# A change to a kernel

A Trainium2 kernel in raw Bass. Each change is traced through the code before it is run; then its result is given, and at the end why.

## The inputs

From the reference program:

~~~python
D_MODEL = 1024
BATCH = 1
SEQ = 1024
DEPTH = 1
CHUNK = 64
Q_BLOCK = 128
HEAD_DIM = 64
DA_HEADS = 4
DA_VDIM = 2 * HEAD_DIM
DA_QK_WIDTH = DA_HEADS * 2 * HEAD_DIM
DA_WIDTH = DA_HEADS * DA_VDIM
SB_HEADS = 8
SB_WIDTH = SB_HEADS * HEAD_DIM
MIX_WIDTH = DA_WIDTH + SB_WIDTH
IN_WIDTH = 2 * DA_QK_WIDTH + DA_WIDTH + 3 * SB_WIDTH
ROPE_THETA = 500000.0
ROPE_DIM = HEAD_DIM // 4
PEER_HEADS = 8
PEER_QDIM = 256
PEER_HALF = PEER_QDIM // 2
N_KEYS = 128
N_EXPERTS = N_KEYS * N_KEYS
PEER_TOPK = 16
PEER_TOKEN_BLOCK = 128
EPS = 1e-6
kernel_name = "hybrid_diffattn_stickbreaking_peer"
_drawn_inputs = setup_inputs
def setup_inputs(seed: int = 0) -> dict:
    key = jax.random.key(seed)
    ks = jax.random.split(key, 12)
    f32 = jnp.float32
    nrm = lambda k, shp, sc: jax.random.normal(k, shp, f32) * sc
    return {
        "x": nrm(ks[0], (BATCH, SEQ, D_MODEL), 1.0),
        "norm1_g": 1.0 + nrm(ks[1], (DEPTH, D_MODEL), 0.02),
        "w_in": nrm(ks[2], (DEPTH, D_MODEL, IN_WIDTH), D_MODEL ** -0.5),
        "da_qk_norm_g": 1.0 + nrm(ks[3], (DEPTH, 2, HEAD_DIM), 0.02),
        "da_lambda": nrm(ks[4], (DEPTH, 4, HEAD_DIM), 0.1),
        "da_subln_g": 1.0 + nrm(ks[5], (DEPTH, DA_VDIM), 0.02),
        "w_out": nrm(ks[6], (DEPTH, MIX_WIDTH, D_MODEL), MIX_WIDTH ** -0.5),
        "norm2_g": 1.0 + nrm(ks[7], (DEPTH, D_MODEL), 0.02),
        "peer_wq": nrm(ks[8], (DEPTH, D_MODEL, PEER_HEADS * PEER_QDIM), D_MODEL ** -0.5),
        "peer_keys": nrm(ks[9], (DEPTH, PEER_HEADS, 2, N_KEYS, PEER_HALF), PEER_HALF ** -0.5),
        "peer_u": nrm(ks[10], (DEPTH, N_EXPERTS, D_MODEL), D_MODEL ** -0.5),
        "peer_v": nrm(ks[11], (DEPTH, N_EXPERTS, D_MODEL), PEER_HEADS ** -0.5),
    }
def setup_inputs(seed=0):
    import zlib
    import numpy as np
    out = dict(_drawn_inputs(seed))
    spreads = {}
    factors = {'da_lambda': 126.824, 'da_subln_g': 2.898, 'norm2_g': 4.259}
    for name, (base, spread) in spreads.items():
        noise = np.random.default_rng([zlib.crc32(name.encode()), seed]).standard_normal(out[name].shape)
        drawn = base * np.exp(spread * noise) if base else spread * noise
        out[name] = __import__('jax').numpy.asarray(drawn.astype(out[name].dtype))
    for name, factor in factors.items():
        out[name] = (out[name] * factor).astype(out[name].dtype)
    return out
~~~

## The kernel

This version passes the check below. Parts that the changes do not touch are left out, as marked.

~~~python
import concourse.bass as bass
from concourse import mybir
from contextlib import ExitStack
F = mybir.dt.float32
R = mybir.dt.float32r
U32 = mybir.dt.uint32
ACT = mybir.ActivationFunctionType
ALU = mybir.AluOpType
AX = mybir.AxisListType
P = 128
T = 1024
D = 1024
C = D // P
TB = T // P
HALF = 512
PEER_HEADS = 8
K = 16
NK = 128
PICKS = PEER_HEADS * K
GB = 2
# ... lines 21 to 23 left out
def project(nc, a_hi, a_lo, ident, cos_d, sin_d, x_d, norm_g_d, w_d, qk_g_d, qT_d, kT_d, v_d):
    G = 6
    ITEMS = 8
    HD = 64
    NH = HALF // HD
    ROT = HD // 4 // 2
    with ExitStack() as c:
        def sb(name, shape, dt=F):
            return c.enter_context(nc.sbuf_tensor(name, shape, dt))
        def sem(name):
            return c.enter_context(nc.semaphore(name))
# ... lines 35 to 87 left out
        def _(sp):
# ... lines 89 to 106 left out
            sp.dma_start(gain[:, :], norm_g_d.unsqueeze(0).to_broadcast([P, D])).then_inc(small_in, 16)
            sp.dma_start(qk_gain[:, :, :], qk_g_d.unsqueeze(0).to_broadcast([P, 2, HD])).then_inc(small_in, 16)
# ... lines 109 to 126 left out
        def _(pool):
            pool.memset(neg_half[:, :], -0.5).then_inc(const_ok, 1)
            pool.wait_ge(const_ok, 1)
            def split_low(g, part):
                s = slice(2 * part, 2 * part + 2)
                pool.wait_ge(w_hi_ok, 4 * g + part + 1)
                pool.tensor_tensor(w_lo[:, g % 2, s], w_raw[:, s], w_hi[:, g % 2, s].bitcast(F),
                                   ALU.subtract).then_inc(w_lo_ok, 1)
# ... lines 135 to 150 left out
        def _(act):
            def split_high(g, part):
# ... lines 153 to 156 left out
                act.activation(w_hi[:, g % 2, s], w_raw[:, s], ACT.Copy).then_inc(w_hi_ok, 1)
            def take_block(tb):
                act.wait_ge(tr_ok, tb + 1)
                act.activation(a_hi[:, :, tb * P:(tb + 1) * P], tr_ps[:, tb % 2], ACT.Copy).then_inc(hi_ok, 1)
# ... lines 161 to 176 left out
            for g in range(G):
                for k in range(ITEMS):
# ... lines 179 to 185 left out
                    else:
                        slot = out_slot(stored)
                        act.wait_ge(pr_ok, n + 1)
                        act.activation(slot, pr_ps[:, n % 4], ACT.Copy,
                                       scale=HD ** -0.5 if g == 3 else 1.0).then_inc(st_ok, 1)
# ... lines 191 to 193 left out
                if g in (1, 2):
                    for pair in range(4):
                        for half in range(2):
                            slot = out_slot(stored)
                            act.wait_ge(qt_ok, 4 * (g - 1) + pair + 1)
                            act.activation(slot, tr_ps[:, pair % 2, 4 * half:4 * half + 4],
                                           ACT.Copy).then_inc(st_ok, 1)
                            stored += 1
        @block.vector
        def _(dve):
            def low(tb):
                dve.wait_ge(hi_ok, tb + 1)
                s = slice(tb * P, (tb + 1) * P)
                dve.tensor_tensor(a_lo[:, :, s], tr_ps[:, tb % 2], a_hi[:, :, s].bitcast(F),
                                  ALU.subtract).then_inc(lo_ok, 1)
# ... lines 209 to 214 left out
            for tb in range(TB + 1):
                if tb < TB:
                    dve.wait_ge(rstd_ok, tb + 1)
                    dve.scalar_tensor_tensor(out=x[:, tb % 4], in0=x[:, tb % 4], scalar=rstd[:, tb:tb + 1],
                                             in1=gain[:, :], op0=ALU.mult, op1=ALU.mult).then_inc(xs_ok, 1)
# ... lines 220 to 224 left out
            for g in range(2):
# ... lines 226 to 231 left out
                dve.tensor_scalar(qk_ss[:, g], qk_ss[:, g], 1.0 / HD, EPS, ALU.mult, ALU.add).then_inc(qvar_ok, 1)
                dve.wait_ge(qrstd_ok, g + 1)
                flat = qk[:, g].rearrange("p b (h d) -> p (b h) d", d=HD)
                dve.tensor_tensor(flat, flat, qk_rstd[:, g].rearrange("p b h -> p (b h)").unsqueeze(2)
                                  .to_broadcast([P, TB * NH, HD]), ALU.mult).then_inc(scaled, 1)
                dve.wait_ge(scaled, g + 1)
                dve.tensor_tensor(flat, flat, qk_gain[:, g].unsqueeze(1).to_broadcast([P, TB * NH, HD]),
                                  ALU.mult).then_inc(gained, 1)
                dve.wait_ge(gained, g + 1)
                for part in range(2):
# ... lines 242 to 253 left out
                    dve.tensor_tensor(t[3], q1, si, ALU.mult).then_inc(rot_mul, 1)
# ... lines 255 to 258 left out
        def _(pe):
# ... lines 260 to 266 left out
            def item(g, k):
# ... lines 268 to 273 left out
                if g in (3, 4):
                    wide = slice((k % 2) * HALF, (k % 2) * HALF + HALF)
# ... lines 276 to 302 left out
def route(nc, a_hi, a_lo, x_first, ident, x_d, w_out_d, norm_g_d, wq_d, keysT_d, h_d, score_d):
# ... lines 304 to 306 left out
    with ExitStack() as c:
        def sb(name, shape, dt=F):
            return c.enter_context(nc.sbuf_tensor(name, shape, dt))
        def sem(name):
            return c.enter_context(nc.semaphore(name))
# ... lines 312 to 352 left out
        def _(sp):
# ... lines 354 to 366 left out
            sp.dma_start(gain[:, :], norm_g_d.unsqueeze(0).to_broadcast([P, D])).then_inc(small_in, 16)
# ... lines 368 to 387 left out
        def _(pool):
            pool.memset(neg_half[:, :], -0.5).then_inc(const_ok, 1)
            pool.wait_ge(const_ok, 1)
            def split_low(g):
                for part in range(4):
                    s = slice(2 * part, 2 * part + 2)
                    pool.wait_ge(w_hi_ok, g)
                    pool.tensor_tensor(w_lo[:, g % 2, s], w_raw[:, s], w_hi[:, g % 2, s].bitcast(F),
                                       ALU.subtract).then_inc(w_lo_ok, 1)
            for part in (0, 2):
                s = slice(2 * part, 2 * part + 2)
                pool.wait_ge(first_hi, part + 1)
                pool.tensor_tensor(w_lo[:, 0, s], w_raw[:, s], w_hi[:, 0, s].bitcast(F),
                                   ALU.subtract).then_inc(first_lo[part], 1)
# ... lines 402 to 411 left out
        def _(act):
            def split_high(g):
# ... lines 414 to 416 left out
                act.activation(w_hi[:, g % 2], w_raw[:, :, :], ACT.Copy).then_inc(w_hi_ok, 1)
# ... lines 418 to 423 left out
            def take_block(tb):
                act.wait_ge(tr_ok, tb + 1)
                act.activation(a_hi[:, :, tb * P:(tb + 1) * P], tr_ps[:, :, :], ACT.Copy).then_inc(hi_ok, 1)
            for part in range(4):
                s = slice(2 * part, 2 * part + 2)
                act.wait_ge(first_in[part], 16)
                act.activation(w_hi[:, 0, s], w_raw[:, s], ACT.Copy).then_inc(first_hi, 1)
# ... lines 431 to 438 left out
            for n in range(SCORED):
# ... lines 440 to 442 left out
                act.activation(qT[:, n % 2], pr_ps[:, n % 4], ACT.Copy).then_inc(q_ok, 1)
# ... lines 444 to 446 left out
        def _(dve):
# ... lines 448 to 456 left out
            def scale(tb):
                dve.wait_ge(rstd_ok, tb + 1)
                dve.scalar_tensor_tensor(out=x_first[:, tb] if tb < GB else xs[:, tb % 2], in0=h[:, tb],
                                         scalar=rstd[:, tb:tb + 1], in1=gain[:, :], op0=ALU.mult,
                                         op1=ALU.mult).then_inc(xs_ok, 1)
            def low(tb):
                dve.wait_ge(hi_ok, tb + 1)
                s = slice(tb * P, (tb + 1) * P)
                dve.tensor_tensor(a_lo[:, :, s], tr_ps[:, :, :], a_hi[:, :, s].bitcast(F),
                                  ALU.subtract).then_inc(lo_ok, 1)
            for part in (1, 3):
                s = slice(2 * part, 2 * part + 2)
                dve.wait_ge(first_hi, part + 1)
                dve.tensor_tensor(w_lo[:, 0, s], w_raw[:, s], w_hi[:, 0, s].bitcast(F),
                                  ALU.subtract).then_inc(first_lo[part], 1)
# ... lines 472 to 475 left out
            for tb in range(TB + 2):
                if tb < TB:
                    add(1, tb)
                if 1 <= tb <= TB:
                    mean(tb - 1)
                    scale(tb - 1)
# ... lines 482 to 489 left out
        def _(pe):
# ... lines 491 to 510 left out
            def query_item(n):
# ... lines 512 to 514 left out
                wide = slice((k % 2) * HALF, (k % 2) * HALF + HALF)
                cols = slice(k // 2 * P, k // 2 * P + P)
                passes = [(w[:, g % 2, ch, cols], a[:, ch, wide]) for ch in range(C)
# ... lines 518 to 546 left out
def hidden(nc, x_hi, x_lo, x_first, iota, iota16, ident, uT_d, u_d, score_d, hid_d, gate_d, pick_v, pick_act,
           blocks=TB):
    H = PEER_HEADS
    SLOTS = 16
    TOK = P // SLOTS
    BATCH = TOK // 2
    STAGE = 64
    PER = STAGE // TOK
# ... lines 555 to 557 left out
    W = TD // 2
    NO_GATES = GB * SLOTS
    LAG = (SLOTS // 2, SLOTS)
    with ExitStack() as c:
        def sb(name, shape, dt=F):
            return c.enter_context(nc.sbuf_tensor(name, shape, dt))
        def sem(name):
            return c.enter_context(nc.semaphore(name))
        u_raw = sb("u_raw", [P, C, P])
        u_hi = sb("u_hi", [P, 2, C, P], R)
# ... lines 568 to 577 stand in the diff
        top_ix = sb("top_ix", [P, H, 2, K], U32)
        top_ixf = sb("top_ixf", [P, H, 2, K])
        best = sb("best", [P, H, K])
        pick = sb("pick", [P, H, K], U32)
        pick_part = sb("pick_part", [P, 2, H, K], U32)
        pick_partf = top.rearrange("p h c k -> p c h k")
        expert = sb("expert", [P, 2, H, K])
        share = sb("share", [P, H, K])
# ... lines 586 to 597 stand in the diff
        turn_ps = c.enter_context(nc.psum_tensor("turn_ps", [P, 4, P], F))
        score_in = sem("score_in")
        u_in = sem("u_in")
        u_hi_ok = sem("u_hi_ok")
        u_lo_ok = sem("u_lo_ok")
# ... lines 603 to 611 stand in the diff
        ranked = sem("ranked")
        looked = sem("looked")
# ... lines 614 to 620 stand in the diff
        late_dotted = [sem("late_dotted0"), sem("late_dotted1")]
        pick_gelu = sem("pick_gelu")
        block = c.enter_context(nc.Block())
        def late(g):
            return score[:, g * PEER_HEADS:(g + 1) * PEER_HEADS].rearrange("p h n -> p (h n)")
        def late_picks(s):
            return [(g, s * LAG[g] // SLOTS) for g in range(GB) if s * LAG[g] % SLOTS == 0]
        @block.sync
        def _(sp):
            def load_u(j):
                sp.dma_start(u_raw[:, :, :], uT_d[bass.ds(j, 1)].rearrange("o p c i -> p (o c) i"))\
                    .then_inc(u_in, 16)
            def load_scores(tb):
                sp.dma_start(score[:, :, :],
                             score_d[bass.ds(tb, 1)].rearrange("o t (h n) -> t (o h) n", n=NK))\
                    .then_inc(score_in, 16)
            def store_gates(tb, s, n):
                cols = slice(n * NK // PARTS, (n + 1) * NK // PARTS)
                sp.wait_ge(gate_ok, (tb - GB) * SLOTS + s + PER)
                sp.dma_start(gate_d[bass.ds(2 * (tb - GB) + s // PER, 1), :, cols].rearrange("o i j t -> i (o j) t"),
                             stage[:, s // PER, cols]).then_inc(stage_out[s // PER], 16)
            def body(tb, phase, ahead, last):
                for s in range(SLOTS):
                    j = tb * SLOTS + s
                    if not (last and s >= SLOTS - 2):
                        sp.wait_ge(u_lo_ok, j + 2)
                        load_u(j + 2)
                    if phase == 0 and s == 7:
                        sp.wait_ge(looked, LOOKS)
                        load_scores(1)
                    if phase == 1 and s == 0:
                        sp.wait_ge(looked, LOOKS * 2)
                        load_scores(2)
                    if s == 15 and ahead and phase:
                        sp.wait_ge(looked, LOOKS * (tb + 2))
                        load_scores(tb + 2)
                    sp.wait_ge(hid_ok, j + 1)
                    sp.dma_start(hid_d[bass.ds(j, 1)].rearrange("o i t -> i (o t)"),
                                 hid[:, s % 2]).then_inc(hid_out[s % 2], 16)
                    if s % PER < PARTS and s >= PER and phase >= GB:
                        store_gates(tb, 0, s % PER)
                    elif s < PARTS and phase > GB:
                        store_gates(tb - 1, PER, s)
# ... lines 664 to 667 left out
            for tb in range(GB + 1):
                body(tb, tb, True, False)
            with sp.Fori(GB + 1, blocks - 2) as tb:
                body(tb, GB + 1, True, False)
            body(blocks - 2, GB + 1, False, False)
            body(blocks - 1, GB + 1, False, True)
            for n in range(PARTS):
                store_gates(blocks - 1, PER, n)
            for s in range(2):
                sp.wait_ge(hid_out[s], 16 * blocks * SLOTS // 2)
                sp.wait_ge(stage_out[s], 16 * PARTS * (blocks - GB))
        @block.scalar
        def _(act):
            def exponents(tb):
                act.wait_ge(ranked, RANKS * tb + 10)
                act.activation(share[:, :, :], share[:, :, :], ACT.Exp).then_inc(exped, 1)
            def round_u(j, s, first):
                act.wait_ge(u_in, 16 * (j + 1))
# ... lines 686 to 701 stand in the diff
                    if not (last and s == SLOTS - 1):
                        round_u(j + 1, (s + 1) % 2, phase == 0 and s == 0)
                    if phase == 0 and s == 6:
# ... lines 705 to 712 stand in the diff
                    act.activation(hid[:, s % 2].rearrange("p (h n) -> p h n", h=2),
                                   hid_ps[:, s % 2, :, 0:W], ACT.Gelu).then_inc(hid_ok, 1)
                    if phase < GB:
                        continue
                    if phase > GB and s % PER == 0:
                        act.wait_ge(stage_out[s // PER], 16 * PARTS * (tb - GB))
                    act.wait_ge(gate_mm, j - NO_GATES + 1)
                    t0 = (s % PER) * TOK
                    act.activation(stage[:, s // PER, :, t0:t0 + TOK].rearrange("p j t -> p t j"),
                                   gate_ps[:, :, :], ACT.Copy).then_inc(gate_ok, 1)
            round_u(0, 0, True)
            for tb in range(GB + 1):
                body(tb, tb, False)
            with act.Fori(GB + 1, blocks - 1) as tb:
                body(tb, GB + 1, False)
            body(blocks - 1, GB + 1, True)
            for g in range(GB):
                act.wait_ge(dotted[g], PICKS - LAG[g])
                act.wait_ge(late_dotted[g], LAG[g])
            act.activation(pick_act[:, :, :], pick_act[:, :, :], ACT.Gelu).then_inc(pick_gelu, 1)
        @block.gpsimd
        def _(pool):
            def low_u(j, s):
# ... lines 736 to 744 stand in the diff
                    pool.wait_ge(late_dotted[g], n)
                else:
                    pool.wait_ge(looked, LOOKS * blocks)
                k = PICKS - LAG[g] + n
# ... lines 749 to 802 stand in the diff
            def keys_first_values(tb):
                reached(score_in, 16 * (tb + 1))
                for h, half in streams:
                    last = dve.max(top[:, h, half, 0:8], score[:, 2 * h + half])
                last.then_inc(ranked, 1)
            def keys_first_indices(tb):
                reached(ranked, RANKS * tb + 1)
# ... lines 810 to 828 left out
            def pair_sums(tb):
                reached(ranked, RANKS * tb + 5)
                dve.tensor_copy(top_ixf[:, :, :, :], top_ix[:, :, :, :])
                dve.tensor_tensor(cand[:, :, :, :], top[:, :, 0].unsqueeze(3).to_broadcast([P, H, K, K]),
                                  top[:, :, 1].unsqueeze(2).to_broadcast([P, H, K, K]),
# ... lines 834 to 851 left out
            def pairs_second(tb):
# ... lines 853 to 855 left out
                last.then_inc(tables, 1)
                dve.wait_ge(tables, TABLES * tb + 1)
                dve.tensor_tensor(share[:, :, :], best[:, :, :],
                                  best[:, :, 0:1].to_broadcast([P, H, K]), ALU.subtract).then_inc(ranked, 1)
# ... lines 860 to 869 left out
            def sum_shares(tb):
                dve.wait_ge(exped, tb + 1)
                dve.tensor_reduce(total[:, 0], share[:, :, :], AX.X, ALU.add).then_inc(looked, 1)
                dve.wait_ge(looked, LOOKS * tb + 7)
                dve.reciprocal(total[:, 1], total[:, 0]).then_inc(tables, 1)
                dve.wait_ge(tables, TABLES * tb + 2)
                dve.tensor_tensor(share[:, :, :], share[:, :, :],
                                  total[:, 1].unsqueeze(2).to_broadcast([P, H, K]), ALU.mult).then_inc(looked, 1)
            def look_equal(tb, half):
# ... lines 879 to 882 left out
                dve.tensor_tensor(cand[:, :, :, :], pick_partf[:, half].unsqueeze(3).to_broadcast([P, H, K, K]),
                                  iota16[:, :].unsqueeze(1).unsqueeze(1).to_broadcast([P, H, K, K]),
                                  ALU.is_equal).then_inc(looked, 1)
            def look_times(tb, half):
                dve.wait_ge(looked, LOOKS * tb + 3 * half + 1)
                dve.tensor_tensor(cand[:, :, :, :], cand[:, :, :, :],
                                  top_ixf[:, :, half].unsqueeze(2).to_broadcast([P, H, K, K]),
                                  ALU.mult).then_inc(looked, 1)
# ... lines 891 to 909 stand in the diff
                if s == 1:
                    keys_first_indices(tb)
                if s == 2:
                    keys_take_out(tb)
                if s == 3:
                    keys_second_values(tb)
# ... lines 916 to 940 left out
                    sum_shares(tb)
            def flat(t):
                return t.rearrange("p h k -> p (h k)")
            def keep_picks(g):
                dve.wait_ge(looked, LOOKS * (g + 1))
                dve.scalar_tensor_tensor(out=pick_u[:, g], in0=flat(expert[:, 0]), scalar=float(NK),
# ... lines 947 to 965 stand in the diff
                dve.scalar_tensor_tensor(out=late(g), in0=late(g), scalar=1.0, in1=x_first[:, g],
                                         op0=ALU.mult, op1=ALU.mult,
                                         accum_out=pick_act[:, g, k:k + 1]).then_inc(late_dotted[g], 1)
            def body(tb, phase, last):
# ... lines 970 to 983 stand in the diff
                    if not last:
                        rank(tb + 1, s)
                if phase == 0:
                    keep_picks(1)
                elif not last:
                    read_tables(tb + 1, phase == 1)
            for s in range(SLOTS):
                rank(0, s)
            keep_picks(0)
            for tb in range(GB + 1):
                body(tb, tb, False)
            with dve.Fori(GB + 1, blocks - 1) as tb:
# ... lines 996 to 1002 stand in the diff
            dve.tensor_tensor(pick_act[:, :, :], pick_act[:, :, :], pick_share[:, :, :], ALU.mult)
        @block.tensor
        def _(pe):
            def turn(tb):
                pe.wait_ge(looked, LOOKS * (tb + 1))
                for n, src in enumerate((expert[:, 0], expert[:, 1], share[:, :, :])):
                    last = pe.transpose(turn_ps[:, n], src.rearrange("p h k -> p (h k)"), ident[:, :])
                last.then_inc(turned, 1)
            def body(tb, phase, last):
                for s in range(SLOTS):
                    j = tb * SLOTS + s
                    pe.wait_ge(u_lo_ok, j + 1)
                    if not (phase == 0 and s < 2):
                        pe.wait_ge(hid_ok, j - 1)
                    n = 0
                    for ch in range(C):
                        for w, x in ((u_hi, x_hi), (u_hi, x_lo), (u_lo, x_hi)):
                            for half in range(2):
                                mm = pe.matmul(hid_ps[:, s % 2, half, 0:W], w[:, s % 2, ch],
                                               x[:, ch, GB * P + half * W:GB * P + (half + 1) * W],
                                               start=n == 0, stop=n == 3 * C - 1)
                            n += 1
                    mm.then_inc(hid_mm, 1)
                    if s == 15 and phase and not last:
                        turn(tb + 1)
                    if phase < GB:
# ... lines 1029 to 1041 stand in the diff
            with pe.Fori(GB + 1, blocks - 1) as tb:
                body(tb, GB + 1, False)
            body(blocks - 1, GB + 1, True)
def attend(nc, ident, mask_da_d, mask_sb_d, mix_hi, mix_lo, lam_d, sub_g_d, qT_d, kT_d, v_d):
    HEADS_A = 4
    HEADS_B = 8
    HD = 64
# ... lines 1049 to 1052 left out
    SCALE = HD ** -0.5
    LAMBDA_INIT = 0.8 - 0.6
    PER = 4
# ... lines 1056 to 1062 left out
    with ExitStack() as c:
        def sb(name, shape, dt=F):
            return c.enter_context(nc.sbuf_tensor(name, shape, dt))
        def sem(name):
            return c.enter_context(nc.semaphore(name))
        mask_raw = sb("mask_raw", [P, 2, P])
        mask = sb("mask", [P, 2, P], R)
        unit = sb("unit", [P, P], R)
# ... lines 1071 to 1093 left out
        s_ps = c.enter_context(nc.psum_tensor("s_ps", [P, 2, T], F))
        wT_ps = c.enter_context(nc.psum_tensor("wT_ps", [P, 2, PER, P], F))
        o_ps = c.enter_context(nc.psum_tensor("o_ps", [P, HALF], F))
        oT_ps = c.enter_context(nc.psum_tensor("oT_ps", [P, HALF], F))
# ... lines 1098 to 1148 left out
        def _(sp):
# ... lines 1150 to 1155 left out
            sp.dma_start(lam[:, :, :], lam_d.unsqueeze(0).to_broadcast([P, 4, HD])).then_inc(small_in, 16)
            sp.dma_start(sub_g[:, :], sub_g_d.unsqueeze(0).to_broadcast([P, P])).then_inc(small_in, 16)
# ... lines 1158 to 1166 left out
        def _(pool):
            pool.memset(half_neg[:, :], -0.5).then_inc(setup, 1)
            pool.wait_ge(setup, 1)
            for h in range(HEADS_A):
# ... lines 1171 to 1173 left out
                pool.tensor_tensor(osq[:, :, :], o[:, h % 2], o[:, h % 2], ALU.mult).then_inc(sq_ok, 1)
# ... lines 1175 to 1177 left out
        def _(act):
            def exps(u):
                h, i = units[u]
                for part in range(2):
# ... lines 1182 to 1185 left out
                    act.activation(prob[:, u % 3, part, 0:(i + 1) * P], s_ps[:, m % 2, 0:(i + 1) * P], ACT.Exp,
                                   scale=SCALE, bias=npeak[:, m % 4:m % 4 + 1],
                                   accum_out=zsum[:, u % 4, part:part + 1]).then_inc(p_ok, 1)
            def take_pieces(u):
                h, i = units[u]
                for n, blocks in enumerate(pieces(i)):
# ... lines 1192 to 1195 left out
                    act.activation(wT[:, at % 4, 0:len(blocks)], wT_ps[:, at % 2, 0:len(blocks)],
                                   ACT.Copy).then_inc(wT_ok, 1)
            def mix_high(h, half):
                act.wait_ge(oT_ok, 2 * h + half + 1)
                act.activation(mix_hi[:, h, half * HALF:(half + 1) * HALF], oT_ps[:, :],
                               ACT.Copy).then_inc(hi_ok, 1)
# ... lines 1202 to 1214 left out
            def softplus_part(n):
# ... lines 1216 to 1222 left out
                act.activation(soft[:, n % 2, w], soft[:, n % 2, w], ACT.Exp, scale=-1.0).then_inc(e_ok, 1)
# ... lines 1224 to 1230 left out
            def mix_high_b(k):
# ... lines 1232 to 1234 left out
                act.activation(mix_hi[rows, 4 + h // 2, half * HALF:(half + 1) * HALF], o_half(k)[rows, :],
                               ACT.Copy).then_inc(hib_ok, 1)
# ... lines 1237 to 1244 left out
        def _(dve):
            def peaks(u):
                h, i = units[u]
                for part in range(2):
# ... lines 1249 to 1255 left out
                    dve.tensor_scalar(npeak[:, m % 4:m % 4 + 1], peak[:, m % 4:m % 4 + 1], -SCALE, None,
                                      ALU.mult).then_inc(npeak_ok, 1)
            def combine_parts(u):
# ... lines 1259 to 1265 left out
                dve.scalar_tensor_tensor(out=ratio[:, u % 4:u % 4 + 1], in0=zsum[:, u % 4, 0:1],
                                         scalar=neg_lam[:, 0:1], in1=zinv[:, u % 4, 1:2],
                                         op0=ALU.mult, op1=ALU.mult).then_inc(ratio_ok, 1)
                dve.wait_ge(ratio_ok, u + 1)
                dve.scalar_tensor_tensor(out=prob[:, u % 3, 0, w], in0=prob[:, u % 3, 1, w],
                                         scalar=ratio[:, u % 4:u % 4 + 1], in1=prob[:, u % 3, 0, w],
                                         op0=ALU.mult, op1=ALU.add).then_inc(w_ok, 1)
            def output(u):
# ... lines 1274 to 1277 left out
                dve.tensor_scalar(o[:, h % 2, i], o_ps[:, 0:P], zinv[:, u % 4, 0:1], None,
                                  ALU.mult).then_inc(o_ok, 1)
            def mean_square(h):
# ... lines 1281 to 1285 left out
                dve.tensor_scalar(var[:, 0], var[:, 0], 1.0 / P, EPS, ALU.mult, ALU.add).then_inc(var_ok, 1)
            def normed(h):
                dve.wait_ge(rstd_ok, h + 1)
                dve.tensor_tensor(o[:, h % 2], o[:, h % 2], var[:, 1].unsqueeze(2).to_broadcast([P, TB, P]),
                                  ALU.mult).then_inc(on_ok, 1)
                dve.wait_ge(on_ok, 2 * h + 1)
                dve.tensor_tensor(o[:, h % 2], o[:, h % 2], sub_g[:, :].unsqueeze(1).to_broadcast([P, TB, P]),
                                  ALU.mult).then_inc(on_ok, 1)
            def mix_low(h, half):
                s = slice(half * HALF, (half + 1) * HALF)
                dve.wait_ge(hi_ok, 2 * h + half + 1)
                dve.tensor_tensor(mix_lo[:, h, s], oT_ps[:, :], mix_hi[:, h, s].bitcast(F),
                                  ALU.subtract).then_inc(lo_ok, 1)
# ... lines 1299 to 1303 left out
            dve.tensor_tensor(lam_prod[:, :, :], lam[:, 0:4:2], lam[:, 1:4:2], ALU.mult).then_inc(lam_ok, 1)
# ... lines 1305 to 1307 left out
            dve.tensor_tensor(neg_lam[:, :], lam_exp[:, 1:2], lam_exp[:, 0:1], ALU.subtract).then_inc(lam_ok, 1)
# ... lines 1309 to 1329 left out
            def logs(n):
# ... lines 1331 to 1338 left out
                dve.tensor_tensor_scan(logw[:, n % 2, w][:, ::-1], ones[:, w], soft[:, n % 2, w][:, ::-1],
                                       0.0, ALU.mult, ALU.subtract).then_inc(scan_ok, 1)
# ... lines 1341 to 1343 left out
            def take_pieces_b(n):
                h, i = units_b[n]
                for m, blocks in enumerate(pieces(i)):
# ... lines 1347 to 1352 left out
                    dve.tensor_copy(wT[:, at % 4, 0:len(blocks)],
                                    wT_ps[:, at % 2, 0:len(blocks)]).then_inc(wTb_ok, 1)
            def mix_low_b(k):
# ... lines 1356 to 1359 left out
                dve.tensor_tensor(mix_lo[rows, 4 + h // 2, s], o_half(k)[rows, :],
                                  mix_hi[rows, 4 + h // 2, s].bitcast(F), ALU.subtract).then_inc(lob_ok, 1)
# ... lines 1362 to 1463 left out
def weigh(nc, v_d, hid_d, gate_d, h_d, pick_v, pick_act, out_d):
# ... lines 1465 to 1468 left out
    PICK = PICKS // GROUPS
    PAIRS = GROUPS // 2
    BANKS = 4
    with ExitStack() as c:
        def sb(name, shape, dt=F):
            return c.enter_context(nc.sbuf_tensor(name, shape, dt))
        def sem(name):
            return c.enter_context(nc.semaphore(name))
# ... lines 1477 to 1484 left out
        pick_now = sb("pick_now4", [P, 2, GB, PICK], U32)
# ... lines 1486 to 1497 left out
        pick_ok = sem("pick_ok4")
# ... lines 1499 to 1503 left out
        def _(sp):
# ... lines 1505 to 1521 left out
            for tb in list(range(GB, TB)) + list(range(GB)):
                if tb >= GB:
                    sp.wait_ge(added, DENSE * (GROUPS - 1) + tb - GB + 1)
                else:
                    sp.wait_ge(picked[tb], PICKS)
# ... lines 1527 to 1529 left out
        def _(act):
            def high(p, s, first):
# ... lines 1532 to 1535 left out
                act.activation(v_hi[:, s], v_raw[:, s], ACT.Copy).then_inc(v_hi_ok, 1)
                act.wait_ge(gated, g + 1)
                act.activation(a_hi[:, s], act_in[:, s], ACT.Copy).then_inc(a_hi_ok, 1)
# ... lines 1539 to 1544 left out
        def _(pool):
            def low(p, s):
                g = 2 * p + s
                pool.wait_ge(pick_ok, g + 1)
                pool.wait_ge(v_hi_ok, g + 1)
                pool.tensor_tensor(v_lo[:, s], v_raw[:, s], v_hi[:, s].bitcast(F),
                                   ALU.subtract).then_inc(v_lo_ok, 1)
# ... lines 1552 to 1557 left out
                pool.tensor_tensor(a_lo[:, s], act_in[:, s], a_hi[:, s].bitcast(F),
                                   ALU.subtract).then_inc(a_lo_ok, 1)
# ... lines 1560 to 1563 left out
        def _(dve):
            def gates(p, s):
                dve.wait_ge(a_in[s], 32 * p + 32)
                a = act_in[:, s].rearrange("p j (q t) -> p j q t", t=STAGE)
                dve.tensor_tensor(a, a, gate_in[:, s].rearrange("p q j t -> p j q t"),
                                  ALU.mult).then_inc(gated, 1)
# ... lines 1570 to 1573 left out
            def add_pick(p, s, n, first):
                k = PICK * (2 * p + s) + n
                dve.wait_ge(found_in[s][n], 16 * GB * (p + 1))
                for b in range(GB):
                    if not first:
                        dve.wait_ge(picked[b], k)
                    dve.scalar_tensor_tensor(out=acc[:, b], in0=found[:, s, b, n],
                                             scalar=pick_act[:, b, bass.ds(k, 1)], in1=acc[:, b],
                                             op0=ALU.mult, op1=ALU.add).then_inc(picked[b], 1)
            def hand_out(p, s):
# ... lines 1584 to 1586 left out
                dve.tensor_copy(pick_now[:, s], pick_v[:, :, bass.ds(PICK * (2 * p + s), PICK)])\
                    .then_inc(pick_ok, 1)
            def body(p, first, last):
                for s in range(2):
                    g = 2 * p + s
                    adds(g, 0, 2)
                    if not (last and s == 1):
                        gates(p + s, 1 - s)
                    adds(g, 2, 3)
                    add_pick(p, s, 0, first and s == 0)
                    adds(g, 3, 5)
                    add_pick(p, s, 1, False)
                    adds(g, 5, DENSE)
                    if not last:
                        hand_out(p + 1, s)
# ... lines 1602 to 1643 left out
def layer(nc, x, norm1_g, w_in, qk_norm_g, lam, subln_g, w_out, norm2_g, wq, keysT, uT, u, v, ident_d, iota_d,
          mask_da_d, mask_sb_d, cos_d, sin_d, out):
    def dram(name, shape):
        return nc.dram_tensor(name, shape, F, kind="Internal").ap()
# ... lines 1648 to 1654 left out
    with ExitStack() as outer:
        pick_v = outer.enter_context(nc.sbuf_tensor("pick_v", [P, GB, PICKS], U32))
        pick_act = outer.enter_context(nc.sbuf_tensor("pick_act", [P, GB, PICKS], F))
        with ExitStack() as c:
            def sb(name, shape, dt=F):
                return c.enter_context(nc.sbuf_tensor(name, shape, dt))
# ... lines 1661 to 1663 left out
            iota = sb("iota", [P, NK])
# ... lines 1665 to 1714 left out
~~~

## The check

Each version is built for the chip and then run in the instruction-level simulator with its race detector on. The run must end, and the outputs must be finite and agree with the reference within bounds. A version can fail by a data race, a semaphore race, a deadlock, NaN or inf, wrong values, a read of memory that it has not written, or a refusal by the build. The simulator fills memory that was never written with NaN and refuses most reads of bytes that still belong to an earlier tile.

## Change 1, to the kernel above

~~~diff
--- before.py
+++ after.py
@@ -568,10 +568,8 @@
         u_lo = sb("u_lo", [P, 2, C, P], R)
         hid = sb("hid", [P, 2, TD])
         stage = sb("stage", [P, 2, NK, STAGE])
-        row_hot = sb("row_hot", [P, 2, BATCH, NK], R)
-        col_hot = sb("col_hot", [P, 2, BATCH, NK])
-        col_hi = sb("col_hi", [P, 2, BATCH, NK], R)
-        col_lo = sb("col_lo", [P, 2, BATCH, NK], R)
+        row_hot = sb("row_hot", [P, 2, TOK, NK])
+        col_gate = sb("col_gate", [P, 2, TOK, NK])
         score = sb("score", [P, 2 * H, NK])
         cand = score.rearrange("p (h x) (y b) -> p h (x y) b", x=2, b=K)
         top = sb("top", [P, H, 2, K])
@@ -586,12 +584,10 @@
         total = sb("total", [P, 2, H])
         row_t = sb("row_t", [P, P])
         col_t = sb("col_t", [P, P])
-        g_hi = sb("g_hi", [P, P], R)
-        g_lo = sb("g_lo", [P, P])
+        g_t = sb("g_t", [P, P])
         tick = sb("tick", [P, 1])
         pick_u = sb("pick_u", [P, GB, PICKS], U32)
         pick_share = sb("pick_share", [P, GB, PICKS])
-        pick_now = sb("pick_now", [P, GB], U32)
         found = sb("found", [P, GB, D])
         hid_ps = c.enter_context(nc.psum_tensor("hid_ps", [P, 2, 2, HALF], F))
         gate_ps = c.enter_context(nc.psum_tensor("gate_ps", [P, TOK, NK], F))
@@ -603,9 +599,9 @@
         hid_mm = sem("hid_mm")
         hid_ok = sem("hid_ok")
         hid_out = [sem("hid_out0"), sem("hid_out1")]
+        row_ok = sem("row_ok")
         col_ok = sem("col_ok")
-        col_hi_ok = sem("col_hi_ok")
-        col_lo_ok = sem("col_lo_ok")
+        table_ok = sem("table_ok")
         gate_mm = sem("gate_mm")
         gate_ok = sem("gate_ok")
         stage_out = [sem("stage_out0"), sem("stage_out1")]
@@ -614,7 +610,7 @@
         exped = sem("exped")
         turned = sem("turned")
         tables = sem("tables")
-        pick_ok = [sem("pick_ok0"), sem("pick_ok1")]
+        kept = sem("kept")
         found_in = [sem("found_in0"), sem("found_in1")]
         dotted = [sem("dotted0"), sem("dotted1")]
         late_in = [sem("late_in0"), sem("late_in1")]
@@ -686,16 +682,6 @@
                 if not first:
                     act.wait_ge(hid_mm, j - 1)
                 act.activation(u_hi[:, s], u_raw[:, :, :], ACT.Copy).then_inc(u_hi_ok, 1)
-            def col_high(j, s, first):
-                for b in range(2):
-                    act.wait_ge(col_ok, 2 * j + b + 1)
-                    if not first:
-                        act.wait_ge(gate_mm, j)
-                    for i in range(BATCH):
-                        t = s * TOK + BATCH * b + i
-                        last = act.activation(col_hi[:, b, i], col_hot[:, b, i], ACT.Copy,
-                                              scale=g_hi[:, t:t + 1].bitcast(F))
-                    last.then_inc(col_hi_ok, 1)
             def body(tb, phase, last):
                 for s in range(SLOTS):
                     j = tb * SLOTS + s
@@ -705,8 +691,6 @@
                         exponents(0)
                     if s == (14 if phase == 0 else 12) and not last:
                         exponents(tb + 1)
-                    if phase >= GB:
-                        col_high(j - NO_GATES, s, phase == GB and s == 0)
                     if not (phase == 0 and s < 2):
                         act.wait_ge(hid_out[s % 2], 8 * (j - s % 2))
                     act.wait_ge(hid_mm, j + 1)
@@ -736,9 +720,13 @@
                 pool.wait_ge(u_hi_ok, j + 1)
                 pool.tensor_tensor(u_lo[:, s % 2], u_raw[:, :, :], u_hi[:, s % 2].bitcast(F),
                                    ALU.subtract).then_inc(u_lo_ok, 1)
-            def gather(g):
+            def gather(g, n):
+                if n:
+                    pool.wait_ge(dotted[g], n)
+                else:
+                    pool.wait_ge(kept, g + 1)
                 pool.indirect_dma_start(found[:, g], None, u_d,
-                                        bass.IndirectOffsetOnAxis(ap=pick_now[:, g:g + 1], axis=0))\
+                                        bass.IndirectOffsetOnAxis(ap=pick_u[:, g, n:n + 1], axis=0))\
                     .then_inc(found_in[g], 16)
             def gather_late(g, n):
                 if n:
@@ -749,54 +737,44 @@
                 pool.indirect_dma_start(late(g), None, u_d,
                                         bass.IndirectOffsetOnAxis(ap=pick_u[:, g, k:k + 1], axis=0))\
                     .then_inc(late_in[g], 16)
+            def row_hots(tb, s, early):
+                j = (tb - GB) * SLOTS + s
+                if s == 0:
+                    pool.wait_ge(table_ok, tb - GB + 1)
+                if not (early and s < 2):
+                    pool.wait_ge(gate_mm, j - 1)
+                for i in range(TOK):
+                    t = s * TOK + i
+                    last = pool.tensor_scalar(row_hot[:, s % 2, i], iota[:, :], row_t[:, t:t + 1], None, ALU.is_equal)
+                last.then_inc(row_ok, 1)
             def body(tb, phase, last):
                 for s in range(SLOTS):
                     j = tb * SLOTS + s
+                    if phase >= GB:
+                        row_hots(tb, s, phase == GB)
                     if not (last and s == SLOTS - 1):
                         low_u(j + 1, s + 1)
-                    if phase < GB:
-                        for g in range(GB):
-                            if j >= LAG[g]:
-                                pool.wait_ge(pick_ok[g], j - LAG[g] + 1)
-                                gather(g)
-                    else:
-                        for b in range(2):
-                            t0 = s * TOK + BATCH * b
-                            pool.wait_ge(col_ok, 2 * (j - NO_GATES) + b + 1)
-                            if not (phase == GB and s == 0):
-                                pool.wait_ge(gate_mm, j - NO_GATES)
-                            pool.wait_ge(pick_ok[b], j - LAG[b] + 1)
-                            pool.tensor_tensor(col_lo[:, b], col_hot[:, b],
-                                               g_lo[:, t0:t0 + BATCH].unsqueeze(2).to_broadcast([P, BATCH, NK]),
-                                               ALU.mult).then_inc(col_lo_ok, 1)
-                            gather(b)
+                    for g in range(GB):
+                        if j >= LAG[g]:
+                            gather(g, j - LAG[g])
                     if last:
                         for g, n in late_picks(s):
                             gather_late(g, n)
             low_u(0, 0)
-            for tb in range(GB + 1):
-                body(tb, tb, False)
-            with pool.Fori(GB + 1, blocks - 1) as tb:
-                body(tb, GB + 1, False)
-            body(blocks - 1, GB + 1, True)
+            for tb in range(blocks):
+                body(tb, tb, tb == blocks - 1)
         @block.vector
         def _(dve):
             streams = [(h, half) for h in range(H) for half in range(2)]
-            wide = iota[:, :].unsqueeze(1).to_broadcast([P, BATCH, NK])
-            def one_hots(tb, s, first):
+            def gate_columns(tb, s, early):
                 j = (tb - GB) * SLOTS + s
-                for b in range(2):
-                    t0 = s * TOK + BATCH * b
-                    if not first:
-                        dve.wait_ge(gate_mm, j)
-                        dve.wait_ge(col_lo_ok, 2 * j - 1 + b)
-                        dve.wait_ge(col_hi_ok, 2 * j - 1 + b)
-                    dve.tensor_tensor(row_hot[:, b], wide,
-                                      row_t[:, t0:t0 + BATCH].unsqueeze(2).to_broadcast([P, BATCH, NK]),
-                                      ALU.is_equal)
-                    dve.tensor_tensor(col_hot[:, b], wide,
-                                      col_t[:, t0:t0 + BATCH].unsqueeze(2).to_broadcast([P, BATCH, NK]),
-                                      ALU.is_equal).then_inc(col_ok, 1)
+                if not (early and s < 2):
+                    dve.wait_ge(gate_mm, j - 1)
+                for i in range(TOK):
+                    t = s * TOK + i
+                    last = dve.tensor_scalar(col_gate[:, s % 2, i], iota[:, :], col_t[:, t:t + 1], g_t[:, t:t + 1],
+                                             ALU.is_equal, ALU.mult)
+                last.then_inc(col_ok, 1)
             def reached(semaphore, value):
                 dve.wait_ge(semaphore, value)
                 dve.memset(tick[:, :], 0.0)
@@ -891,19 +869,16 @@
             def look_sum(tb, half):
                 dve.wait_ge(looked, LOOKS * tb + 3 * half + 2)
                 dve.tensor_reduce(expert[:, half], cand[:, :, :, :], AX.X, ALU.add).then_inc(looked, 1)
-            TABLES = 4
+            TABLES = 2
             def read_tables(tb, first):
                 dve.wait_ge(turned, tb - GB + 1)
                 if not first:
-                    dve.wait_ge(col_hi_ok, 2 * SLOTS * (tb - GB))
-                    dve.wait_ge(col_lo_ok, 2 * SLOTS * (tb - GB))
+                    dve.wait_ge(row_ok, SLOTS * (tb - GB))
+                    dve.wait_ge(col_ok, SLOTS * (tb - GB))
                 dve.tensor_copy(row_t[:, :], turn_ps[:, 0])
                 dve.tensor_copy(col_t[:, :], turn_ps[:, 1])
-                dve.tensor_copy(g_hi[:, :], turn_ps[:, 2]).then_inc(tables, 1)
-                dve.wait_ge(tables, TABLES * tb + 3)
-                dve.tensor_tensor(g_lo[:, :], turn_ps[:, 2], g_hi[:, :].bitcast(F),
-                                  ALU.subtract).then_inc(tables, 1)
-                dve.wait_ge(tables, TABLES * tb + 4)
+                dve.tensor_copy(g_t[:, :], turn_ps[:, 2]).then_inc(table_ok, 1)
+                dve.wait_ge(table_ok, tb - GB + 1)
             def rank(tb, s):
                 if s == 0:
                     keys_first_values(tb)
@@ -947,19 +922,12 @@
                                          in1=flat(expert[:, 1]), op0=ALU.mult, op1=ALU.add)
                 dve.scalar_tensor_tensor(out=pick_v[:, g], in0=flat(expert[:, 1]), scalar=float(NK),
                                          in1=flat(expert[:, 0]), op0=ALU.mult, op1=ALU.add)
-                dve.tensor_copy(pick_share[:, g], flat(share[:, :, :])).then_inc(tables, 1)
-                dve.wait_ge(tables, TABLES * g + 3)
-                dve.tensor_copy(pick_now[:, g:g + 1], pick_u[:, g, 0:1]).then_inc(pick_ok[g], 1)
-                dve.memset(tick[:, :], 0.0).then_inc(tables, 1)
-                dve.wait_ge(tables, TABLES * g + 4)
-            def dot(g, n, last):
+                dve.tensor_copy(pick_share[:, g], flat(share[:, :, :])).then_inc(kept, 1)
+            def dot(g, n):
                 dve.wait_ge(found_in[g], 16 * (n + 1))
                 dve.scalar_tensor_tensor(out=found[:, g], in0=found[:, g], scalar=1.0, in1=x_first[:, g],
                                          op0=ALU.mult, op1=ALU.mult,
                                          accum_out=pick_act[:, g, bass.ds(n, 1)]).then_inc(dotted[g], 1)
-                if not last:
-                    dve.wait_ge(dotted[g], n + 1)
-                    dve.tensor_copy(pick_now[:, g:g + 1], pick_u[:, g, bass.ds(n + 1, 1)]).then_inc(pick_ok[g], 1)
             def dot_late(g, n):
                 k = PICKS - LAG[g] + n
                 dve.wait_ge(late_in[g], 16 * (n + 1))
@@ -970,14 +938,14 @@
                 for s in range(SLOTS):
                     j = tb * SLOTS + s
                     if phase >= GB:
-                        one_hots(tb, s, phase == GB and s == 0)
+                        gate_columns(tb, s, phase == GB)
                     if phase == 0:
                         if s % 2 and s > 1:
-                            dot(0, s // 2 - 1, False)
+                            dot(0, s // 2 - 1)
                     else:
-                        dot(0, j - 1 - LAG[0], False)
+                        dot(0, j - 1 - LAG[0])
                         if phase > 1 or s:
-                            dot(1, j - 1 - LAG[1], False)
+                            dot(1, j - 1 - LAG[1])
                     if last and s:
                         for g, n in late_picks(s - 1):
                             dot_late(g, n)
@@ -996,7 +964,7 @@
                 body(tb, GB + 1, False)
             body(blocks - 1, GB + 1, True)
             for g in range(GB):
-                dot(g, PICKS - LAG[g] - 1, True)
+                dot(g, PICKS - LAG[g] - 1)
             for g, n in late_picks(SLOTS - 1):
                 dot_late(g, n)
             dve.wait_ge(pick_gelu, 1)
@@ -1029,13 +997,11 @@
                         continue
                     if not (phase == GB and s == 0):
                         pe.wait_ge(gate_ok, j - NO_GATES)
+                    pe.wait_ge(row_ok, j - NO_GATES + 1)
+                    pe.wait_ge(col_ok, j - NO_GATES + 1)
                     for t in range(TOK):
-                        b, i = t // BATCH, t % BATCH
-                        if i == 0:
-                            pe.wait_ge(col_hi_ok, 2 * (j - NO_GATES) + b + 1)
-                            pe.wait_ge(col_lo_ok, 2 * (j - NO_GATES) + b + 1)
-                        pe.matmul(gate_ps[:, t], row_hot[:, b, i], col_hi[:, b, i], start=True, stop=False)
-                        mm = pe.matmul(gate_ps[:, t], row_hot[:, b, i], col_lo[:, b, i], start=False, stop=True)
+                        mm = pe.matmul(gate_ps[:, t], row_hot[:, s % 2, t], col_gate[:, s % 2, t],
+                                       start=True, stop=True)
                     mm.then_inc(gate_mm, 1)
             for tb in range(GB + 1):
                 body(tb, tb, False)
~~~

### Trace

1. The hunks, in order.
   - SBUF: `row_hot` becomes `[P, 2, TOK, NK]` F. `col_gate` replaces `col_hot`, `col_hi` and `col_lo`. `g_t` replaces `g_hi` and `g_lo`. `pick_now` goes.
   - Semaphores: `row_ok`, `table_ok` and `kept` come; `col_hi_ok`, `col_lo_ok` and `pick_ok[2]` go.
   - ACT: `col_high` goes.
   - Pool: `gather(g, n)` takes its index from `pick_u`, `row_hots` is new, and the loop is fully unrolled.
   - DVE: `gate_columns` replaces `one_hots`, `TABLES` goes 4 to 2, and `read_tables`, `keep_picks` and `dot` lose waits and copies.
   - PE: one fp32 matmul per token instead of two.

2. Space. TOK = 128/16 = 8 and BATCH = 4. Before, four buffers of 2·4·128·4 = 4096 B made 16384 B. After, two of 8192 B make 16384 B. `g_lo` (512 B) and `pick_now` are saved, so the total falls. PSUM tensors are unchanged.

3. `TABLES`. Does anything still count to 4? Printed increments per block are `pairs_second` (+1, waited at `TABLES * tb + 1`) and `reciprocal` (+1, waited at `TABLES * tb + 2`). The old third and fourth came from `read_tables` or `keep_picks`, both removed. Block 0 ends at 2, block 1 waits for 3 and 4, block 7 for 15 and 16. The counts agree.

4. `keep_picks` and `gather`. Three DVE ops write `pick_u`, `pick_v` and `pick_share`; the last has `.then_inc(kept, 1)`. VectorE is strict FIFO by the Trainium skill's advanced engine details, so the last op's completion covers the earlier two. `gather(0, 0)` at j=8 waits `kept` ≥ 1, and `gather(1, 0)` at j=16 waits `kept` ≥ 2, raised at the end of body 0. Later gathers follow those waits in Pool order. Nothing writes `pick_u[:, g]` again, so an index still being read by a DMA cannot change.

5. Is `found[:, g]` overwritten too early? `gather(g, n)` waits `dotted[g]` ≥ n, which dot n−1 raises after reading and writing `found`. The dot waits `found_in[g]` ≥ 16(n+1), with only one gather in flight per semaphore. At j=127, n is 119 for g=0 and 111 for g=1; late picks begin at 120 and 112. No gap or overlap.

6. Removed DVE waits in `dot` and `keep_picks`. Did `rank` lean on them? The prologue `for s in range(SLOTS): rank(0, s)` runs with no dot between its steps. The next writes of `expert` and `share` come behind DVE waits on `looked` or `tables` whose increments follow `keep_picks` in the queue. Each dot writes its own `pick_act` column; ACT waits `dotted[g]` ≥ 120 and 112 at the end.

7. Tables. `read_tables(2, True)` runs at the end of body 1 after `turned` ≥ 1; the third copy raises `table_ok` to 1, and DVE waits for it before `gate_columns` uses `col_t` and `g_t` as pointer scalars. That wait matters, since the drain alone leaves such scalars stale. Pool waits `table_ok` ≥ tb−1 at s=0. Overwriting: for tb=3, DVE waits `row_ok` ≥ 16 and `col_ok` ≥ 16, hence all readers of block 2 are finished. For tb=7 it waits 80, the five earlier gated blocks.
   `turn_ps`: PE's next `turn` waits for `looked` counts that DVE reaches only after this `read_tables`. Ordered.

8. Slots of `row_hot` and `col_gate`. Gate item j uses slot s%2. Items 0 and 1 skip the wait (`early and s < 2`); item 2 waits `gate_mm` ≥ 1, so item 0 has been read; item 16 waits 15, meaning item 14; item 95 waits 94. PE waits `row_ok` and `col_ok` ≥ j+1. Each is incremented by one engine only, once per item, on its eighth op. For Pool, could the eighth op finish before a sibling's share? Its semaphore fires when all eight Q7 cores have finished it, each core runs its instructions in order, and Pool never reads `row_hot` itself. No exposed bytes.

9. Deadlock at a block edge. Pool at tb=3, s=0 waits `table_ok` ≥ 2 before `low_u(49)`. DVE needs `turned` ≥ 2, from PE at j=47, s=15, which needs `u_lo_ok` ≥ 48: `low_u(47)` was issued at Pool item 46. `low_u(48)` was issued at item 47, which satisfies SP's `u_lo_ok` ≥ 49 for `load_u(49)`. The turn needs `looked` for block 3, from `rank(3, ·)` in DVE body 2; its `exped` comes from ACT at s=12. `row_ok` ≥ 16 needs Pool's item 15, which waits only for `gate_mm` ≥ 14. PE's `turn` sits before gate item 15, and nothing on this path needs item 15. No cycle.

10. Deadlock inside a block and in phase 0. At j, Pool's gather waits for a dot at DVE item j (n=j−9 for g=0, j−17 for g=1), whose data came from Pool item j−1. In phase 0, Pool j=15 needs `dotted[0]` ≥ 7, reached by dot 6 at DVE s=15; its gather was issued at j=14. The old `pick_ok` expressed the same edge. `row_hots` before `low_u(j+1)` needs gate item j−2 only, whose `gate_ok` predecessor is ACT item j−3. Forward progress holds.

11. PE and operands. `gate_ps` is two banks of four tokens. Each matmul now has `start=True, stop=True`; nothing accumulates later, so clearing bits in the bank harms no neighbour. WAR on `gate_ps` keeps `gate_ok` ≥ j. Both operands are fp32 in SBUF, output fp32, 128 columns. Pool's `tensor_scalar` reads SBUF `iota` and `row_t` and writes SBUF, touching no PSUM. The value is (iota == col)·gate, contracted over picks with (iota == row): the old product without its hi/lo split, with at least the same precision.

12. ACT. The removed `col_high` took waits on `col_ok` and `gate_mm` for its own buffers only; the `stage` copy still waits `gate_mm` ≥ j−31. Where `iota` is loaded is left out; `hidden` had no wait for it before either, so the verdict rests on no claim there. Other uses of the deleted `wide` in left-out lines cannot be seen.

13. Weighing. No printed line gives a fault. The riskiest new access is Pool's read of `row_t` across block edges, closed by `pool.wait_ge(table_ok, tb - GB + 1)` on one side and `dve.wait_ge(row_ok, SLOTS * (tb - GB))` on the other. The remaining doubt is builder acceptance of the fp32 matmul and of the Pool compare. A pass is expected.

Verdict before the run: it passes the check (chance of passing: 86 in 100).

### Result

The version passed the check. It also gave the right result on a Trainium2 chip.

## Why change 1 passed

A near version failed with a data race:

~~~text
RaceCondition: Single-core race (core 0)
READ(pulse) without proper synchronization with prior op WRITE(pulse) which is Pool instruction #92, but this READ is only synchronized with Pool instructions through #91.
Prior Instruction I-9853 :  PL TensorTensor wait:S[pick_ok0]>=1 out=[dt.float32@pulse_set:[[1, 128], [1, 1]]] in=[dt.float32@pulse_set:[[1, 128], [1, 1]], dt.float32@pulse_set:[[1, 128], [1, 1]]] op=AluOpType.mult 
Current Instruction I-9860 :  PL TensorTensor wait:S[pick_ok0]>=2 out=[dt.float32@pulse_set:[[1, 128], [1, 1]]] in=[dt.float32@pulse_set:[[1, 128], [1, 1]], dt.float32@pulse_set:[[1, 128], [1, 1]]] op=AluOpType.mult 
~~~

From that version to this one (the hunks that bear on the fault; 4 others are left out):

~~~diff
--- before.py
+++ after.py
@@ -587,8 +587,6 @@
         g_t = sb("g_t", [P, P])
         tick = sb("tick", [P, 1])
-        pulse = sb("pulse", [P, 1])
         pick_u = sb("pick_u", [P, GB, PICKS], U32)
         pick_share = sb("pick_share", [P, GB, PICKS])
-        pick_now = sb("pick_now", [P, GB], U32)
         found = sb("found", [P, GB, D])
         hid_ps = c.enter_context(nc.psum_tensor("hid_ps", [P, 2, 2, HALF], F))
@@ -725,9 +721,11 @@
                 pool.tensor_tensor(u_lo[:, s % 2], u_raw[:, :, :], u_hi[:, s % 2].bitcast(F),
                                    ALU.subtract).then_inc(u_lo_ok, 1)
-            def pause():
-                pool.tensor_tensor(pulse[:, :], pulse[:, :], pulse[:, :], ALU.mult)
-            def gather(g):
+            def gather(g, n):
+                if n:
+                    pool.wait_ge(dotted[g], n)
+                else:
+                    pool.wait_ge(kept, g + 1)
                 pool.indirect_dma_start(found[:, g], None, u_d,
-                                        bass.IndirectOffsetOnAxis(ap=pick_now[:, g:g + 1], axis=0))\
+                                        bass.IndirectOffsetOnAxis(ap=pick_u[:, g, n:n + 1], axis=0))\
                     .then_inc(found_in[g], 16)
             def gather_late(g, n):
@@ -744,8 +742,6 @@
                 if s == 0:
                     pool.wait_ge(table_ok, tb - GB + 1)
-                    pause()
                 if not (early and s < 2):
                     pool.wait_ge(gate_mm, j - 1)
-                    pause()
                 for i in range(TOK):
                     t = s * TOK + i
@@ -760,19 +756,12 @@
                         low_u(j + 1, s + 1)
                     for g in range(GB):
-                        if phase >= GB or j >= LAG[g]:
-                            pool.wait_ge(pick_ok[g], j - LAG[g] + 1)
-                            pause()
-                            gather(g)
+                        if j >= LAG[g]:
+                            gather(g, j - LAG[g])
                     if last:
                         for g, n in late_picks(s):
                             gather_late(g, n)
-            pool.memset(pulse[:, :], 0.0).then_inc(pulse_ok, 1)
-            pool.wait_ge(pulse_ok, 1)
             low_u(0, 0)
-            for tb in range(GB + 1):
-                body(tb, tb, False)
-            with pool.Fori(GB + 1, blocks - 1) as tb:
-                body(tb, GB + 1, False)
-            body(blocks - 1, GB + 1, True)
+            for tb in range(blocks):
+                body(tb, tb, tb == blocks - 1)
         @block.vector
         def _(dve):
~~~

The easiest place to break was Pool's queue, which now gets its gather index and `row_t` straight from DVE. `gather(g, n)` reads `pick_u[:, g, n:n+1]` after `pool.wait_ge(kept, g + 1)` or `pool.wait_ge(dotted[g], n)`. The second wait also frees `found[:, g]`. `row_t` has `pool.wait_ge(table_ok, tb - GB + 1)` before the reads, and `dve.wait_ge(row_ok, SLOTS * (tb - GB))` before the rewrite.

No Pool compute instruction in `hidden` reads what an earlier Pool instruction wrote. The near version broke exactly that. Its `pause()` multiplied `pulse` by itself in place, and `pool.wait_ge(pulse_ok, 1)` covered only the memset. The message pairs I-9853, waiting on `pick_ok0` at 1, with I-9860, waiting at 2. These are the pauses before gathers 0 and 1 of g=0. The `pick_ok` wait orders Pool after DVE, but the second read was synchronized with Pool only through #91, while the write was #92.

The rule comes from the message: a Pool read needs synchronization with the earlier Pool write. The Trainium skill's GPSIMD page states the hazard where a different core wrote the partitions. Both pauses use the same start and the same cores, so harm on a chip is not shown (not run). Removing `pulse` removes the pair.

The trace in hindsight. The forecast was right. Steps 4, 5, 7 and 8 decide it: index, `found`, tables and slots each have a wait, and step 8 notes that "Pool never reads `row_hot` itself".

Step 4, "strict FIFO by the Trainium skill's advanced engine details": that page gives queue depths; the FIFO statement is on the PSUM and TensorE pages.

Step 10, "needs gate item j−2 only": at `s == 0` `row_hots` also waits `table_ok`, the edge step 9 traced.

The other numbers recount correctly: 16384 B, 119 and 111, 80, 95 against 94.

Step 12 left `iota` loading and other uses of `wide` open; the result settles both, along with step 13's doubt about the fp32 matmul and the Pool compare.

To carry over. When a change adds or drops Pool compute instructions, list each one that reads bytes an earlier Pool compute instruction wrote and look for a wait on the increment of that write or of a later Pool compute instruction, or an explicit drain, between the two; a wait on another engine does not by itself order the pair. When a staged index copy is dropped, check that the table read directly is ordered after its writer and not rewritten later.
